# A change to a kernel

A Trainium2 kernel in raw Bass. Each change is traced through the code before it is run; then its result is given, and at the end why.

## The inputs

From the reference program:

~~~python
D_MODEL = 1024
BATCH = 1
SEQ = 1024
DEPTH = 2
N_META = 16
A_HEADS = 8
HEAD_DIM = 64
A_WIDTH = A_HEADS * HEAD_DIM
KV_RANK = 256
IDX_HEADS = 4
IDX_DIM = 64
TOPK_MAX = 256
Q_BLOCK = 128
ROPE_THETA = 500000.0
ROT_DIM = HEAD_DIM // 4
B_HEADS = 8
B_HEAD_DIM = 64
B_WIDTH = B_HEADS * B_HEAD_DIM
DECAY_LORA = 64
AAA_LORA = 64
MV_LORA = 32
GATE_LORA = 160
GN_EPS = 64e-5
FFN_HIDDEN = 4 * D_MODEL
NORM_EPS = 1e-6
A_COLS = A_WIDTH + KV_RANK + IDX_HEADS * IDX_DIM + IDX_DIM + IDX_HEADS
B_COLS = 3 * B_WIDTH + DECAY_LORA + AAA_LORA + GATE_LORA
IN_COLS = A_COLS + B_COLS
kernel_name = "hymba_dsa_rwkv7_hybrid_trunk"
~~~

The reference program's inputs, by name, type and shape:

~~~text
x: float32 [1, 1024, 1024]
meta_tokens: float32 [16, 1024]
norm_mix_pre: float32 [2, 1024]
norm_mix_post: float32 [2, 1024]
norm_ffn_pre: float32 [2, 1024]
norm_ffn_post: float32 [2, 1024]
w_in: float32 [2, 1024, 2916]
mu_shift: float32 [2, 1824]
kv_norm: float32 [2, 256]
w_uk: float32 [2, 256, 64]
w_uv: float32 [2, 256, 64]
idx_k_norm_g: float32 [2, 64]
idx_k_norm_b: float32 [2, 64]
time_w0: float32 [2, 512]
time_w2: float32 [2, 64, 512]
time_a0: float32 [2, 512]
time_a2: float32 [2, 64, 512]
time_g2: float32 [2, 160, 512]
time_k_k: float32 [2, 512]
time_k_a: float32 [2, 512]
time_r_k: float32 [2, 512]
ln_x_w: float32 [2, 512]
ln_x_b: float32 [2, 512]
w_in_vmix: float32 [1, 1024, 32]
mu_vmix: float32 [1, 32]
time_v0: float32 [1, 512]
time_v2: float32 [1, 32, 512]
w_o: float32 [2, 1024, 1024]
w_up: float32 [2, 1024, 4096]
w_down: float32 [2, 4096, 1024]
~~~

## The kernel

This version passes the check below. Parts that the changes do not touch are left out, as marked.

~~~python
from contextlib import ExitStack, contextmanager
import numpy as np
import concourse.bass as bass
from concourse import mybir
F32 = mybir.dt.float32
I32 = mybir.dt.int32
U8 = mybir.dt.uint8
ALU = mybir.AluOpType
ACT = mybir.ActivationFunctionType
P = 128
D = 1024
KT = D // P
SEQ, META = 1024, 16
T = SEQ + META
DEPTH = 2
SLICES, SW = 3, 348
W = SLICES * SW
CH = 64
NCH = -(-T // CH)
ZW = NCH * CH
HEAD = 64
TOPK = 256
# ... lines 23 to 25 left out
QB = 128
NQB = -(-T // QB)
FIRST_SEL = TOPK // QB
NSEL = NQB - FIRST_SEL
RING = 4
NEG = -1.0e30
MASKED = -3.0e38
NORM_EPS, GN_EPS = 1e-6, 64e-5
DECAY = float(np.exp(-0.5))
LEVELS = 6
Z_MISC, Z_KI, Z_QI, Z_C, Z_Q, Z_R, Z_K, Z_V, Z_LORA, Z_XG = 0, 1, 2, 4, 6, 10, 14, 18, 22, 23
NZ = 24
# ... lines 38 to 45 left out
CONSTS = dict(ident=P, ones=P, blockmean=P, rot=P, causal=P, strict=P, inv0=P, inv0t=P,
              levels=(LEVELS - 1) * P, incl=CH, nincl=CH, reset=ZW, bits=31, eps=2)
# ... lines 48 to 51 left out
AUX = dict(w2a2=512, g2a=512, g2b=512, uk=2 * P, uv=2 * HEAD, cos=W, sin=W)
# ... lines 53 to 56 left out
ARENA = KT * W + MT_FFN * W
U0, Z0 = 0, KT * W
SC0 = Z0 + NZ * ZW
SEL_W = [min(P * (b + 1), T) for b in range(NQB)]
SC_AT = [sum(SEL_W[FIRST_SEL:b]) for b in range(NQB)]
TAIL0 = SC0 + sum(SEL_W[FIRST_SEL:])
HID0 = KT * W
assert TAIL0 + 1 + W <= ARENA
X_S0 = U0
X_Y0 = Z0 + Z_Q * ZW
X_A0 = Z0 + Z_QI * ZW
X_KK0 = SC0
MIX0 = Z0 + Z_R * ZW
H0 = MIX0 + KT * W
SQ0 = H0 + KT * W
KEY0 = U0
VAL0 = KEY0 + W
SM0 = VAL0 + NQB * HEAD
# ... lines 75 to 81 stand in the diff
              [ARENA, ARENA + 2 * W]]
    sizes = dict(kap0=512, kap1=512, bh=512, kh=512, vh=512, km=512, bm=512, vm=512, abt=512, akt=512, m=512, mt=512,
                 x=512, off=512, u=512, s=512, ep0=4 * (CH + 1), ep1=4 * (CH + 1), en=256,
                 rt0=256, rt1=256, lb=256, lk=256)
    at = {}
    for name, n in sizes.items():
        space = next(s for s in spaces if s[0] + n <= s[1])
        at[name] = space[0]
        space[0] += n
    return at
CB = chunk_buffers()
def constants():
# ... lines 94 to 100 left out
    put("ident", (row == col))
    put("ones", np.ones((P, P)))
    put("blockmean", same / HEAD)
    rot = np.zeros((P, P), np.float32)
    for h in (0, HEAD):
# ... lines 106 to 119 left out
    put("reset", np.broadcast_to(np.arange(ZW) % CH != 0, (P, ZW)))
    put("bits", np.broadcast_to((1 << np.arange(30, -1, -1)).astype(np.int32), (P, 31)).copy().view(np.float32))
    put("eps", np.broadcast_to(np.array([NORM_EPS, GN_EPS], np.float32), (P, 2)))
    inv = (500000.0 ** (-np.arange(0, 16, 2) / 16)).astype(np.float32)
    ang = (np.arange(T, dtype=np.float32)[:, None] * inv[None]).astype(np.float64)
# ... lines 125 to 129 left out
class Tally:
    def __init__(self, eng, sems, **credit):
        self.eng, self.sems, self.n, self.i, self.per = eng, sems, dict(credit), None, {}
    def value(self, name, more=0):
        n = self.n[name] + more
        return self.i * self.per.get(name, 0) + n if self.i is not None and self.per.get(name, 0) else n
    def next(self, name, more=1):
        self.n[name] = self.n.get(name, 0) + more
        return self.value(name)
    def skip(self, name, more):
        self.n[name] = self.n.get(name, 0) + more
    @contextmanager
    def loop(self, times, **per):
# ... lines 143 to 149 left out
        for name, n in self.n.items():
            was = start.get(name, 0)
            assert n - was == per.get(name, 0), (name, n - was, per.get(name, 0))
            self.n[name] = was + times * (n - was)
def trunk(nc, h_in, units, small, params, consts, rope, out):
    with ExitStack() as ctx:
        def sb(name, cols, dt=F32):
            return ctx.enter_context(nc.sbuf_tensor(name, [P, cols], dt))
        arena = sb("arena", ARENA)
# ... lines 159 to 163 left out
        wi = sb("wi", 4 * NQB)
        stat = sb("stat", 32)
        omka = sb("omka", 4)
        ps = ctx.enter_context(nc.psum_tensor("ps", [P, 8, 512], F32))
        h_dram = nc.dram_tensor("h_scratch", (KT, P, W), F32, kind="Internal").ap()
        att_dram = nc.dram_tensor("att_scratch", (P, 4, W), F32, kind="Internal").ap()
        v_dram = nc.dram_tensor("vfirst_scratch", (4, P, T), F32, kind="Internal").ap()
        names = (
            "dve_done", "act_done",
            "consts_in", "small_in", "h_loaded", "h_stored", "v_stored", "v_in", "att_stored", "att_in",
            "out_stored",
            "unit_done",
            "tile_out", "z_ready",
# ... lines 177 to 184 stand in the diff
            "post_in", "post_ready", "vmix_ready")
        S = {n: ctx.enter_context(nc.semaphore(n)) for n in names}
        landed = [ctx.enter_context(nc.semaphore(f"unit_landed{k}")) for k in range(RING)]
        block = ctx.enter_context(nc.Block())
        def tile(base, k=0, n=W, stride=W):
            return arena[:, base + k * stride:base + k * stride + n]
        def four(base, n, stride=ZW):
            return arena[:, base:base + 4 * stride].rearrange("p (g n) -> p g n", n=stride)[:, :, 0:n]
        def z(j, n=W):
            return tile(Z0, j, n, ZW)
        def thirds(ap):
            return ap.rearrange("p (s n) -> p s n", s=SLICES)
        def banks(b):
            return ps[:, b:b + SLICES, 0:SW]
# ... lines 199 to 205 left out
        def cb(name, n):
            at = CB[name]
            return arena[:, at:at + n] if at < ARENA else ax("cos", at - ARENA, n)
        def cb4(name, n=P):
            return cb(name, 4 * n).rearrange("p (g n) -> p g n", g=4)
        def bank4(b, n=P, c0=0):
            return ps[:, b, c0:c0 + 4 * n].rearrange("p (g n) -> p g n", g=4)
        def over4(ap):
            return ap.unsqueeze(1).broadcast_to([P, 4, ap.shape[1]])
        ident = const("ident")
        eps_norm, eps_gn = const("eps")[:, 0:1], const("eps")[:, 1:2]
        stage = arena[:, TAIL0:TAIL0 + 1 + W]
        rstd = arena[:, TAIL0:TAIL0 + W]
        junk = [arena[:, TAIL0 + 1048 + 264 * j:TAIL0 + 1048 + 264 * (j + 1)].bitcast(U8) for j in range(3)]
        mask01 = arena[:, TAIL0:TAIL0 + 2 * P]
# ... lines 221 to 225 left out
        key = tile(KEY0)
        val = arena[:, VAL0:VAL0 + NQB * HEAD].rearrange("p (b d) -> p b d", d=HEAD)
        sm = [tile(SM0, j) for j in range(3)]
        pt = [arena[:, PT0 + j * NQB * P:PT0 + (j + 1) * NQB * P].rearrange("p (b q) -> p b q", q=P)
              for j in range(2)]
        osb = arena[:, OSB0:OSB0 + 4 * P]
        att_t = arena[:, ATT0:ATT0 + 4 * P].rearrange("p (g q) -> p g q", g=4)
        flat = ps[:, :, :].rearrange("p b n -> p (b n)")
        relu = [arena[:, Z0 + NZA * ZW + 512 * j:Z0 + NZA * ZW + 512 * (j + 1)] for j in range(4)]
        yv = lambda g, n=W: tile(X_Y0, g, n, ZW)
        def sc(b):
            a = SC0 + SC_AT[b]
            return arena[:, a:a + SEL_W[b]]
        def rows(b):
            return min(QB, T - b * QB)
        def slice_(s):
# ... lines 242 to 248 stand in the diff
            for k in range(RING):
                sp.dma_start(ring[:, k * D:(k + 1) * D], units[k]).then_inc(landed[k], 16)
            with sp.Fori(1, DEPTH * UNITS // RING) as i:
                for k in range(RING):
                    sp.wait_ge(S["unit_done"], i * RING + (k + 1 - RING))
                    sp.dma_start(ring[:, k * D:(k + 1) * D],
                                 units[bass.ds(i * RING + k, 1)].rearrange("a p n -> (a p) n")).then_inc(landed[k], 16)
        @block.gpsimd
        def _(pool):
            w = Tally(pool, S)
            def dma(o, i, name):
                nc.gpsimd.dma_start(o, i).then_inc(S[name], 16)
            dma(cst[:, :], consts, "consts_in")
            dma(prm[:, :], params, "consts_in")
            for k in range(KT):
                dma(h_at(k), h_in[k], "h_loaded")
            for l in range(DEPTH):
                dma(ax("w2a2", 0, NA_ - 2 * W), small[l], "small_in")
                dma(ax("cos", 0, 2 * W), rope, "small_in")
                if l:
                    pool.wait_ge(S["h_ready"], w.next("h_ready"))
                    for k in range(KT):
                        dma(h_dram[k], h_at(k), "h_stored")
                    pool.wait_ge(S["h_stored"], w.next("h_stored", 16 * KT))
                pool.wait_ge(S["z_all"], w.next("z_all"))
                if l == 0:
                    for g in range(4):
# ... lines 276 to 281 stand in the diff
                    pool.wait_ge(S["attn_done"], w.next("attn_done"))
                    for g in range(4):
                        dma(tile(X_KK0, g, T, ZW), v_dram[g], "v_in")
                pool.wait_ge(S["att_stored"], w.next("att_stored", 16 * NQB))
                pool.wait_ge(S["rwkv_done"], w.next("rwkv_done"))
                dma(four(X_A0, T), att_dram[:, :, 0:T], "att_in")
# ... lines 288 to 290 left out
                for k in range(KT):
                    dma(h_at(k), h_dram[k] if l else h_in[k], "h_loaded")
                pool.wait_ge(S["h_ready"], w.next("h_ready"))
                for k in range(KT):
                    dma(h_dram[k], h_at(k), "h_stored")
                pool.wait_ge(S["h_stored"], w.next("h_stored", 16 * KT))
                pool.wait_ge(S["down_out"], w.next("down_out"))
                for k in range(KT):
                    dma(h_at(k), h_dram[k], "h_loaded")
            pool.wait_ge(S["h_ready"], w.next("h_ready"))
            for k in range(KT):
                dma(out[k], h_at(k), "out_stored")
            pool.wait_ge(S["out_stored"], w.next("out_stored", 16 * KT))
        @block.tensor
        def _(pe):
            w = Tally(pe, S)
            mm = nc.tensor.matmul
            def project(count, rhs, first, group=1):
                tiles_in = max(2, RING // group)
                visits = tiles_in * group // RING
                with w.loop(count // tiles_in, tile_out=tiles_in) as i:
                    for j in range(tiles_in):
                        pe.wait_ge(S["tile_out"], w.next("tile_out"))
                        b = SLICES * (j % 2)
                        for g in range(group):
                            u = j * group + g
                            pe.wait_ge(landed[u % RING], i * (16 * visits) + 16 * ((first + u) // RING + 1))
                            for k in range(KT):
                                for s in range(SLICES):
                                    ins = mm(ps[:, b + s, 0:SW],
# ... lines 321 to 324 left out
            def norm_sums(count, sq):
                for k in range(count):
# ... lines 327 to 330 left out
                    ins.then_inc(S["sq_used"], 1)
# ... lines 332 to 339 left out
            def pe_chunk(w, odd):
# ... lines 341 to 390 left out
                for half in range(2):
                    pe.wait_ge(S["u_out"], w.next("u_out"))
                    for g in pairs(half):
# ... lines 394 to 398 left out
                        ins = mm(y, u_[:, g], lb[:, g], start=False, stop=True)
# ... lines 400 to 407 left out
            for l in range(DEPTH):
# ... lines 409 to 413 left out
                pe.wait_ge(S["tile_out"], w.value("tile_out", 2))
# ... lines 415 to 418 left out
                for b in range(NQB):
                    n = rows(b)
                    ins = nc.tensor.transpose(ps[0:n, 6, 4 * b:4 * b + 4], z(Z_MISC)[64:68, b * QB:b * QB + n],
                                              ident[64:68, 64:68])
                ins.then_inc(S["wi_ready"], 1)
                pe.wait_ge(S["idx_in"], w.next("idx_in"))
                for j, (b, k0, kn, h) in enumerate(logits):
                    pe.wait_ge(S["relu_ready"], w.next("relu_ready"))
                    r, n = HEAD * (h % 2), rows(b)
                    mm(ps[0:n, j % 4, 0:kn], z(Z_QI + h // 2)[r:r + HEAD, b * QB:b * QB + n],
                       z(Z_KI)[r:r + HEAD, k0:k0 + kn], start=True, stop=True).then_inc(S["logit_ready"], 1)
                pe.wait_ge(S["relu_ready"], w.value("relu_ready", 4))
                project(NZ - NZA, lambda k: tile(U0, k), base + NZA)
                pe.wait_ge(S["tile_out"], w.value("tile_out", 2))
                for s in range(SLICES):
                    for k in range(2):
                        mm(ps[:, s, 0:SW], ax("uk", k * P, P), z(Z_C + k)[:, slice_(s)],
                           start=(k == 0), stop=(k == 1))
                for b in range(NQB):
                    n = rows(b)
                    for k in range(2):
                        ins = mm(ps[0:n, 3 + b // 8, (b % 8) * HEAD:(b % 8 + 1) * HEAD],
                                 z(Z_C + k)[:, b * QB:b * QB + n], ax("uv", k * HEAD, HEAD),
                                 start=(k == 0), stop=(k == 1))
# ... lines 443 to 489 stand in the diff
                    nonlocal njob
                    pe.wait_ge(S["lora_out"], w.next("lora_out"))
                    b = SLICES * (njob % 2)
                    for s in range(SLICES):
                        ins = mm(ps[:, b + s, 0:SW], a, x[:, slice_(s)], start=True, stop=True)
                    ins.then_inc(S["lora_ready"], 1)
# ... lines 496 to 503 left out
                pe.wait_ge(S["lora_out"], w.value("lora_out", 2))
                for g in range(4):
                    pe.wait_ge(S["kk_out"], w.next("kk_out"))
# ... lines 507 to 509 left out
                for g in range(4):
# ... lines 511 to 514 left out
                    for s in range(SLICES):
                        mm(ps[:, 3 + s, 0:SW], ax("g2a")[:, c], z(Z_XG)[:, slice_(s)], start=True, stop=False)
                        ins = mm(ps[:, 3 + s, 0:SW], ax("g2b")[0:32, c], z(Z_MISC)[0:32, slice_(s)],
# ... lines 518 to 521 left out
                project(KT, lambda k: tile(X_A0, k, W, ZW) if k < 4 else yv(k - 4), base + NZ)
# ... lines 523 to 525 left out
                project(MT_FFN, lambda k: tile(U0, k), base + NZ + KT)
                pe.wait_ge(S["hid_ready"], w.next("hid_ready"))
                project(KT, lambda k: tile(HID0, k), base + NZ + KT + MT_FFN, group=FFN // D)
                norm_sums(KT, sq_at)
        @block.scalar
        def _(act):
            w = Tally(act, S)
# ... lines 533 to 542 stand in the diff
                    act.wait_ge(S["sq_used"], w.next("sq_used"))
                    go(sq[k % 2], src(k), ACT.Square).then_inc(S["sq_ready"], 1)
                act.wait_ge(S["sq_used"], w.value("sq_used", 2))
                go(thirds(rstd), banks(0), ACT.Sqrt, bias=eps_norm, scale=1.0 / n).then_inc(S["root_ready"], 1)
            def copies(count, dst, func=ACT.Copy, group=1):
                with w.loop(count // 2, unit_done=2 * group, tile_out=2) as i:
                    for j in range(2):
                        act.wait_ge(S["unit_done"], w.next("unit_done", group))
                        go(thirds(dst(i * 2 + j)), banks(SLICES * j), func).then_inc(S["tile_out"], 1)
                        w.skip("tile_out", 1)
            def z_copies(count):
                with w.loop(count // 2, unit_done=2, tile_out=2, z_ready=2):
                    for j in range(2):
                        act.wait_ge(S["unit_done"], w.next("unit_done"))
                        act.wait_ge(S["z_ready"], w.next("z_ready"))
                        go(thirds(stage[:, 1:1 + W]), banks(SLICES * j), ACT.Copy).then_inc(S["tile_out"], 1)
                        w.skip("tile_out", 1)
            def act_factors(w, i, odd):
                cs = four(X_S0, ZW)[:, :, bass.ds(i * CH, CH)]
                go(cb4("ep%d" % odd, CH + 1)[:, :, 1:], cs, ACT.Exp, scale=-DECAY)
                go(cb4("en", CH), cs, ACT.Exp, scale=DECAY).then_inc(S["exp_ready"], 1)
            def act_chunk(w, i, odd, last=False):
                act.wait_ge(S["pairs_ready"], w.next("pairs_ready"))
                go(cb4("vm"), bank4(2), ACT.Copy)
                go(cb4("km"), bank4(4), ACT.Copy)
                go(cb4("bm"), bank4(5), ACT.Copy, scale=-1.0).then_inc(S["km_out"], 1)
# ... lines 569 to 571 left out
                for n in range(1, LEVELS):
                    for half in range(2):
                        act.wait_ge(S["x_ready"], w.next("x_ready"))
                        go(cb("x", 512)[:, 256 * half:256 * (half + 1)], ps[:, half, 0:256],
                           ACT.Copy).then_inc(S["x_out"], 1)
                for ready, dst, b, done in (("w_ready", "x", (0, 1), "w_out"), ("u_mm", "u", (2, 5), "u_out")):
                    for half in range(2):
                        act.wait_ge(S[ready], w.next(ready))
                        go(cb(dst, 512)[:, 256 * half:256 * (half + 1)], ps[:, b[half], 0:256],
                           ACT.Copy).then_inc(S[done], 1)
                act.wait_ge(S["s_ready"], w.next("s_ready", 2))
                go(four(X_Y0, ZW)[:, :, bass.ds(i * CH, CH)], bank4(3, CH), ACT.Copy).then_inc(S["y_out"], 1)
            act.wait_ge(S["consts_in"], 32)
            for l in range(DEPTH):
# ... lines 586 to 591 left out
                act.wait_ge(S["z_ready"], w.value("z_ready", 1))
                squares(2, lambda k: z(Z_C + k), zsq, KV)
                act.wait_ge(S["var_ready"], w.next("var_ready"))
                go(thirds(z(21)), banks(SLICES), ACT.Sqrt, bias=eps_norm, scale=1.0).then_inc(S["root_ready"], 1)
                for j, (b, k0, kn, h) in enumerate(logits):
                    act.wait_ge(S["logit_ready"], w.next("logit_ready"))
                    act.wait_ge(S["relu_used"], w.next("relu_used"))
                    go(relu[j % 4][0:rows(b), 0:kn], ps[0:rows(b), j % 4, 0:kn], ACT.Relu).then_inc(S["relu_ready"], 1)
                z_copies(NZ - NZA)
                act.wait_ge(S["kv_ready"], w.next("kv_ready"))
                go(thirds(key), banks(0), ACT.Copy).then_inc(S["act_done"], 1)
                go(val[:, 0:8, :], ps[:, 3, :].rearrange("p (b d) -> p b d", d=HEAD), ACT.Copy)\
# ... lines 604 to 627 stand in the diff
                go(z(Z_XG), z(Z_XG), ACT.Sigmoid).then_inc(S["act_done"], 1)
                act.wait_ge(S["act_done"], w.next("act_done"))
                go(z(Z_MISC)[0:32], z(Z_MISC)[0:32], ACT.Sigmoid).then_inc(S["act_done"], 1)
                act.wait_ge(S["act_done"], w.next("act_done"))
                act.sem_inc(S["lora_in"], 1)
                outs = [(dst, name, g) for g in range(4) for dst, name in ((X_S0, "w0"), (X_A0, "a0"))]
                outs += [(X_Y0, "v0", g) for g in range(4)] if l else []
                for j, (dst, name, g) in enumerate(outs):
                    act.wait_ge(S["lora_ready"], w.next("lora_ready"))
                    go(thirds(tile(dst, g, W, ZW)), banks(SLICES * (j % 2)), ACT.Sigmoid,
                       bias=par(l, name, g), scale=1.0).then_inc(S["lora_out"], 1)
                    w.skip("lora_out", 1)
                act.wait_ge(S["kk_sq"], w.next("kk_sq"))
                go(four(X_Y0, W), four(X_Y0, W), ACT.Sqrt).then_inc(S["root_ready"], 1)
# ... lines 642 to 648 left out
                for g in range(4):
                    act.wait_ge(S["var_ready"], w.next("var_ready"))
                    go(thirds(tile(X_S0, 1)), banks(SLICES), ACT.Sqrt, bias=eps_gn, scale=1.0)\
                        .then_inc(S["root_ready"], 1)
                copies(KT, lambda k: arena[:, bass.ds(k * W + MIX0, W)])
                act.wait_ge(S["tile_out"], w.value("tile_out"))
# ... lines 655 to 657 left out
                act.wait_ge(S["h_stored"], w.next("h_stored", 16 * KT * (1 if l == 0 else 2)))
                copies(MT_FFN, lambda k: arena[:, bass.ds(k * W + HID0, W)], ACT.Relu)
                copies(KT, lambda k: arena[:, bass.ds(k * W + U0, W)], group=FFN // D)
                act.wait_ge(S["tile_out"], w.value("tile_out"))
                act.sem_inc(S["down_out"], 1)
                squares(KT, f_at, sq_at, D)
# ... lines 664 to 670 stand in the diff
            def do(ins):
                ins.then_inc(S["dve_done"], 1)
                dve.wait_ge(S["dve_done"], w.next("dve_done"))
            def scale_all(l, count, src, dst, gain, root=None):
                dve.wait_ge(S["root_ready"], w.next("root_ready"))
                do(v.reciprocal(rstd, rstd))
                for k in range(count):
                    do(v.scalar_tensor_tensor(dst(k), src(k), par(l, gain, k), rstd, ALU.mult, ALU.mult))
            def z_tile(l, j):
                dve.wait_ge(S["tile_out"], w.next("tile_out"))
                dst = arena[:, bass.ds(j * ZW + Z0, W)]
                do(v.tensor_tensor(dst, stage[:, 0:W], stage[:, 1:1 + W], ALU.subtract))
                v.scalar_tensor_tensor(dst, dst, prm[:, bass.ds(j + (l * NP_ + PCOL["mu"]), 1)],
                                              stage[:, 1:1 + W], ALU.mult, ALU.add).then_inc(S["z_ready"], 1)
                dve.wait_ge(S["z_ready"], w.next("z_ready"))
            def ropes(tiles_, tmp):
                dve.sem_inc(S["rot_in"], 1)
                for j, x in enumerate(tiles_):
                    if j + 1 < len(tiles_):
                        dve.sem_inc(S["rot_in"], 1)
# ... lines 691 to 693 left out
                    do(v.tensor_tensor(x, x, tmp, ALU.add))
            count, pos, mag, cand, trial, acc = (sel[:, j * NSEL:(j + 1) * NSEL] for j in range(6))
            mag_i, cand_i, acc_i = mag.bitcast(I32), cand.bitcast(I32), acc.bitcast(I32)
            def count_ge():
                for b in range(FIRST_SEL, NQB):
                    j, n = b - FIRST_SEL, rows(b)
                    do(v.tensor_scalar(junk[j % 3][0:n, 0:SEL_W[b]], sc(b)[0:n], trial[0:n, j:j + 1], None,
                                       ALU.is_ge, ALU.add, accum_out=count[0:n, j:j + 1]))
            def first_step():
                do(v.memset(sel[:, :], 0.0))
                count_ge()
                do(v.tensor_scalar(acc, count, float(TOPK), None, ALU.is_ge))
                do(v.tensor_scalar(pos, acc, 2.0, -1.0, ALU.mult, ALU.add))
                do(v.memset(count[:, NSEL - 1:NSEL], float(T)))
            def bit_step(bit):
                bit_i = const("bits").bitcast(I32)[:, bass.ds(bit, 1)]
                do(v.tensor_tensor(cand_i, mag_i, bit_i.broadcast_to([P, NSEL]), ALU.bitwise_or))
                do(v.tensor_tensor(trial, cand, pos, ALU.mult))
                count_ge()
                do(v.tensor_scalar(acc, count, float(TOPK), 0.5, ALU.is_ge, ALU.subtract))
                do(v.tensor_tensor(trial, acc, pos, ALU.mult))
                do(v.tensor_scalar(acc_i, trial, 0.0, -1.0, ALU.is_gt, ALU.mult))
                do(v.scalar_tensor_tensor(mag_i, acc_i, bit_i, mag_i, ALU.bitwise_and, ALU.bitwise_or))
            def last_step():
                lo, hi = count.bitcast(I32), trial.bitcast(I32)
                do(v.tensor_scalar(lo, mag_i, 0xFFFF, None, ALU.bitwise_and))
                do(v.tensor_scalar(hi, mag_i, 16, None, ALU.logical_shift_right))
                do(v.tensor_scalar(lo, lo, 1.0, None, ALU.add))
                do(v.tensor_scalar(cand_i, lo, 16, None, ALU.logical_shift_right))
                do(v.tensor_tensor(hi, hi, cand_i, ALU.add))
                do(v.tensor_scalar(lo, lo, 0xFFFF, None, ALU.bitwise_and))
                do(v.tensor_scalar(hi, hi, 16, None, ALU.logical_shift_left))
                do(v.tensor_tensor(cand_i, hi, lo, ALU.bitwise_or))
# ... lines 727 to 743 stand in the diff
                dve.wait_ge(S["exp_ready"], w.next("exp_ready"))
                for name, src, f in (("kap%d" % odd, X_KK0, ep[:, :, 0:CH]), ("bh", X_A0, en),
                                     ("kh", Z0 + Z_K * ZW, en)):
                    for r in (0, HEAD):
                        v.tensor_tensor(cb4(name)[r:r + HEAD, :, r:r + CH], four(src, ZW)[r:r + HEAD, :, at],
                                        f[r:r + HEAD], ALU.mult)
                for r in (0, HEAD):
                    v.tensor_copy(cb4("vh")[r:r + HEAD, :, r:r + CH], four(Z0 + Z_V * ZW, ZW)[r:r + HEAD, :, at])
                v.tensor_tensor(cb4("rt%d" % odd, CH), four(Z0 + Z_R * ZW, ZW)[:, :, at], ep[:, :, 1:],
                                ALU.mult).then_inc(S["bd_ready"], 1)
            def over2(ap):
                return ap.unsqueeze(1).broadcast_to([P, 2, ap.shape[1]])
            def dve_chunk(w, i, odd, last=False):
                half2 = lambda name, half: cb4(name)[:, 2 * half:2 * half + 2]
                bank2 = lambda b0, b1, half: bank4(b1 if half else b0)[:, 0:2]
                level = [over2(const("levels")[:, j * P:(j + 1) * P]) for j in range(LEVELS - 1)]
                dve.wait_ge(S["pairs_ready"], w.next("pairs_ready"))
                for half in range(2):
                    m, mt, off, abt = (half2(n, half) for n in ("m", "mt", "off", "abt"))
                    if half == 0:
                        v.tensor_tensor(cb4("abt"), bank4(0), over4(const("strict")), ALU.mult)\
                            .then_inc(S["dve_done"], 1)
                        abt_done = w.next("dve_done")
                    v.tensor_tensor(m, bank4(1)[:, 2 * half:2 * half + 2], over2(const("inv0")), ALU.mult)\
                        .then_inc(S["dve_done"], 1)
                    m_done = w.next("dve_done")
                    dve.wait_ge(S["dve_done"], abt_done)
                    v.tensor_tensor(off, abt, level[0], ALU.mult)
                    dve.wait_ge(S["dve_done"], m_done)
                    v.tensor_tensor(m, m, over2(ident), ALU.add).then_inc(S["m_ready"], 1)
                    do(v.tensor_tensor(mt, abt, over2(const("inv0t")), ALU.mult))
                    v.tensor_tensor(mt, mt, over2(ident), ALU.add).then_inc(S["mt_ready"], 1)
# ... lines 776 to 800 left out
            for l in range(DEPTH):
                scale_all(l, KT, h_at, lambda k: tile(U0, k), "mix_pre")
                dve.sem_inc(S["u_ready"], 1)
# ... lines 804 to 812 left out
                dve.sem_inc(S["rot_in"], 1)
# ... lines 814 to 816 left out
                dve.sem_inc(S["rot_in"], 1)
                dve.wait_ge(S["root_ready"], w.next("root_ready"))
                do(v.reciprocal(z(21), z(21)))
                do(v.scalar_tensor_tensor(ki, ki, par(l, "ig"), z(21), ALU.mult, ALU.mult))
                do(v.tensor_scalar(ki, ki, par(l, "ib"), None, ALU.add))
                ropes([ki, z(Z_QI), z(Z_QI + 1)], z(20))
                dve.wait_ge(S["wi_ready"], w.next("wi_ready"))
                do(v.tensor_scalar(wi[:, 0:32], ps[:, 6, 0:32], 1.0 / 16, None, ALU.mult))
                do(v.tensor_scalar(wi[0:rows(8), 32:36], ps[0:rows(8), 6, 32:36], 1.0 / 16, None, ALU.mult))
                dve.sem_inc(S["idx_in"], 1)
                for j, (b, k0, kn, h) in enumerate(logits):
                    n = rows(b)
                    dve.wait_ge(S["relu_ready"], w.next("relu_ready"))
                    o, r, c = sc(b)[0:n, k0:k0 + kn], relu[j % 4][0:n, 0:kn], wi[0:n, 4 * b + h:4 * b + h + 1]
                    if h == 0:
                        ins = v.tensor_scalar(o, r, c, None, ALU.mult)
                    else:
                        ins = v.scalar_tensor_tensor(o, r, c, o, ALU.mult, ALU.add)
                    ins.then_inc(S["relu_used"], 1)
                    dve.wait_ge(S["relu_used"], 4 + l * len(logits) + j + 1)
                for b in range(FIRST_SEL, NQB):
                    n = rows(b)
                    d = sc(b)[0:n, b * QB:b * QB + n]
                    do(v.tensor_tensor(d, d, const("causal")[0:n, 0:n], ALU.add))
                do(v.memset(stage[:, 0:1], 0.0))
                first_step()
                with w.loop((NZ - NZA) // 2, tile_out=2, z_ready=2, dve_done=2 + 5 * (6 + NSEL)) as i:
# ... lines 844 to 848 left out
                    bit_step(i * 5 + 3)
                    bit_step(i * 5 + 4)
                dve.sem_inc(S["z_all"], 1)
                bit_step(30)
                last_step()
                dve.wait_ge(S["kv_out"], w.next("kv_out"))
# ... lines 855 to 890 stand in the diff
                    dve.wait_ge(S["lora_out"], 2 + 8 + 12)
                    vf, vv, gate = four(X_KK0, T), four(Z0 + Z_V * ZW, T), four(X_Y0, T)
                    do(v.tensor_tensor(vf, vf, vv, ALU.subtract))
                    do(v.tensor_tensor(vf, vf, gate, ALU.mult))
                    do(v.tensor_tensor(vv, vv, vf, ALU.add))
                else:
                    dve.wait_ge(S["lora_out"], 2 + 8)
                dve.wait_ge(S["att_stored"], 16 * NQB * (l + 1))
                do(v.memset(four(X_S0, ZW)[:, :, W:ZW], 0.0))
                do(v.memset(four(X_A0, ZW)[:, :, W:ZW], 0.0))
                for g in range(4):
                    kk = tile(X_KK0, g, ZW, ZW)
                    do(v.tensor_scalar(kk, z(Z_K + g, ZW), par(l, "kk", g), None, ALU.mult))
                    do(v.tensor_tensor(yv(g), kk[:, 0:W], kk[:, 0:W], ALU.mult))
                    dve.sem_inc(S["kk_in"], 1)
                do(v.tensor_scalar(omka[:, :], par(l, "ka", 0, 4), -1.0, 1.0, ALU.mult, ALU.add))
                for g in range(4):
                    s = tile(X_S0, g, ZW, ZW)
                    do(v.tensor_tensor_scan(s, const("reset"), s, 0.0, ALU.mult, ALU.add))
                for g in range(4):
                    dve.wait_ge(S["kk_ready"], w.next("kk_ready"))
                    v.tensor_scalar(thirds(yv(g)), banks(SLICES * (g % 2)), float(HEAD), 1e-24, ALU.mult, ALU.max).then_inc(S["dve_done"], 1)
                    dve.wait_ge(S["dve_done"], w.next("dve_done"))
                    dve.sem_inc(S["kk_out"], 1)
                dve.sem_inc(S["kk_sq"], 1)
                dve.wait_ge(S["root_ready"], w.next("root_ready"))
                kk4, y4, a4, k4 = four(X_KK0, W), four(X_Y0, W), four(X_A0, W), four(Z0 + Z_K * ZW, W)
                do(v.reciprocal(y4, y4))
                do(v.tensor_tensor(kk4, kk4, y4, ALU.mult))
                for g in range(4):
                    do(v.tensor_scalar(yv(g), tile(X_A0, g, W, ZW), par(l, "ka", g), omka[:, g:g + 1],
                                       ALU.mult, ALU.add))
# ... lines 923 to 928 left out
                dve.sem_inc(S["scan_ready"], 1)
                dve.sem_inc(S["rwkv_in"], 1)
                dve_operands(w, 0, 0)
                with w.loop(NCH // 2, exp_ready=2, pairs_ready=2, mx_ready=2 * (4 * LEVELS - 6), s_ready=4,
                            s_out=4, dve_done=2 * 7) as i:
# ... lines 934 to 937 left out
                dve.wait_ge(S["y_out"], w.value("y_out"))
                dve.sem_inc(S["rwkv_done"], 1)
                dve.sem_inc(S["post_in"], 1)
                for g in range(4):
# ... lines 942 to 945 left out
                    dve.sem_inc(S["post_in"], 1)
                    do(v.scalar_tensor_tensor(t2, z(Z_R + g), par(l, "rk", g), z(Z_K + g), ALU.mult, ALU.mult))
                    dve.wait_ge(S["root_ready"], w.next("root_ready"))
                    dve.sem_inc(S["post_in"], 1)
# ... lines 950 to 955 left out
                    if g < 3:
                        dve.sem_inc(S["post_in"], 1)
# ... lines 958 to 960 left out
                dve.sem_inc(S["mix_ready"], 1)
                w.skip("tile_out", KT)
# ... lines 963 to 966 left out
                dve.sem_inc(S["h_ready"], 1)
                scale_all(l, KT, h_at, lambda k: tile(U0, k), "ffn_pre")
                dve.sem_inc(S["u_ready"], 1)
                with w.loop(MT_FFN, tile_out=1, dve_done=1) as i:
                    dve.wait_ge(S["tile_out"], w.next("tile_out"))
                    x = arena[:, bass.ds(i * W + HID0, W)]
                    do(v.tensor_tensor(x, x, x, ALU.mult))
                dve.sem_inc(S["hid_ready"], 1)
                w.skip("tile_out", KT)
# ... lines 976 to 979 left out
                dve.sem_inc(S["h_ready"], 1)
# ... lines 981 to 1032 left out
~~~

## The check

Each version is built for the chip and then run in the instruction-level simulator with its race detector on. The run must end, and the outputs must be finite and agree with the reference within bounds. A version can fail by a data race, a semaphore race, a deadlock, NaN or inf, wrong values, a read of memory that it has not written, or a refusal by the build. The simulator fills memory that was never written with NaN and refuses most reads of bytes that still belong to an earlier tile.

## Change 1, to the kernel above

~~~diff
--- before.py
+++ after.py
@@ -75,7 +75,8 @@
 PT0 = SM0 + 3 * W
 OSB0 = PT0 + 2 * NQB * P
 ATT0 = OSB0 + 4 * P
-assert ATT0 + 4 * P <= Z0
+QX0 = ATT0 + 4 * P
+assert QX0 + P <= Z0
 def chunk_buffers():
     spaces = [[X_S0 + 4 * ZW, Z0], [Z0 + Z_KI * ZW, Z0 + (Z_KI + 1) * ZW],
               [Z0 + Z_LORA * ZW, Z0 + (Z_LORA + 1) * ZW], [X_KK0 + 4 * ZW, ARENA],
@@ -177,8 +178,8 @@
             "sq_ready", "sq_used", "root_ready", "u_ready", "h_ready", "mix_ready", "hid_ready", "down_out",
             "rot_in", "rot_ready", "var_ready", "wi_ready", "wi_out", "c_ready",
             "idx_in", "logit_ready", "relu_ready", "relu_used",
-            "kv_ready", "kv_out", "attn_in", "score_ready", "scores_free", "sm_ready", "prob_ready",
-            "pt_ready", "pt_out", "pv_ready", "osb_ready", "att_turned", "att_out", "attn_done", "z_all",
+            "kv_ready", "kv_out", "attn_in", "score_ready", "sm_ready", "prob_ready",
+            "pt_ready", "pt_out", "pv_ready", "osb_ready", "att_out", "mask_ready", "mask_spread", "attn_done", "z_all",
             "lora_in", "lora_ready", "lora_out", "kk_in", "kk_ready", "kk_out", "kk_sq",
             "rwkv_in", "scan_ready", "exp_ready", "bd_ready", "pairs_ready", "km_out", "m_ready", "mt_ready", "x_ready", "x_out",
             "mx_ready", "w_ready", "w_out", "u_mm", "u_out", "s_ready", "s_out", "y_out", "rwkv_done",
@@ -242,7 +243,11 @@
             return slice(s * SW, (s + 1) * SW)
         logits = [(b, k0, min(512, SEL_W[b] - k0), h) for b in range(FIRST_SEL, NQB)
                   for k0 in range(0, SEL_W[b], 512) for h in range(4)]
-        jobs = [(b, h) for b in range(NQB) for h in range(8)]
+        assert 8 * rows(NQB - 1) == P
+        packed = NQB - 1
+        jobs = [(b, h) for b in range(packed) for h in range(8)] + [(packed, 7)]
+        jrows = lambda b: P if b == packed else QB
+        qx = arena[:, QX0:QX0 + P]
         turns = lambda b: [(k0, min(4, b + 1 - k0)) for k0 in range(0, b + 1, 4)]
         @block.sync
         def _(sp):
@@ -276,6 +281,12 @@
                         dma(v_dram[g], z(Z_V + g, T), "v_stored")
                 for b in range(NQB):
                     n = rows(b)
+                    if b == packed - 1:
+                        pool.wait_ge(S["mask_ready"], w.next("mask_ready"))
+                        r = rows(packed)
+                        for h in range(1, 8):
+                            a = SC0 + SC_AT[packed]
+                            dma(arena[h * r:(h + 1) * r, a:a + T], sc(packed)[0:r], "mask_spread")
                     pool.wait_ge(S["att_out"], w.next("att_out"))
                     dma(att_dram[:, :, b * QB:b * QB + n], att_t[:, :, 0:n], "att_stored")
                 if l:
@@ -443,47 +454,58 @@
                 ins.then_inc(S["kv_ready"], 1)
                 rotate([key] + [z(Z_Q + j) for j in range(4)])
                 pe.wait_ge(S["attn_in"], w.next("attn_in"))
-                for u in range(len(jobs) + 2):
+                turned = 0
+                for u in range(len(jobs) + 3):
                     if u < len(jobs):
                         b, h = jobs[u]
-                        n, r = rows(b), HEAD * (h % 2)
-                        pe.wait_ge(S["scores_free"], w.next("scores_free"))
+                        n, r = jrows(b), HEAD * (h % 2)
+                        if u >= 2:
+                            pe.wait_ge(S["sm_ready"], w.next("sm_ready"))
                         for k0 in range(0, SEL_W[b], 512):
                             kn = min(512, SEL_W[b] - k0)
                             c = (u % 2) * SLICES * 512 + k0
-                            ins = mm(flat[0:n, c:c + kn], z(Z_Q + h // 2)[r:r + HEAD, b * QB:b * QB + n],
-                                     key[r:r + HEAD, k0:k0 + kn], start=True, stop=True)
+                            if b == packed:
+                                ins = mm(flat[:, c:c + kn], qx, key[:, k0:k0 + kn], start=True, stop=True)
+                            else:
+                                ins = mm(flat[0:n, c:c + kn], z(Z_Q + h // 2)[r:r + HEAD, b * QB:b * QB + n],
+                                         key[r:r + HEAD, k0:k0 + kn], start=True, stop=True)
                         ins.then_inc(S["score_ready"], 1)
                     if 1 <= u <= len(jobs):
                         b, h = jobs[u - 1]
-                        n = rows(b)
+                        n = jrows(b)
                         pe.wait_ge(S["prob_ready"], w.next("prob_ready"))
                         for k0, kc in turns(b):
                             pe.wait_ge(S["pt_out"], w.next("pt_out"))
                             for kb in range(k0, k0 + kc):
                                 kn = rows(kb)
-                                ins = nc.tensor.transpose(ps[0:kn, 6, (kb - k0) * P:(kb - k0) * P + n],
-                                                          sm[(u - 1) % 3][0:n, kb * P:kb * P + kn], ident[0:n, 0:n])
+                                ins = nc.tensor.transpose(
+                                    ps[0:kn, 5 + turned % 2, (kb - k0) * P:(kb - k0) * P + n],
+                                    sm[(u - 1) % 3][0:n, kb * P:kb * P + kn], ident[0:n, 0:n])
                             ins.then_inc(S["pt_ready"], 1)
-                    if u >= 2:
+                            turned += 1
+                    if u >= 3 and jobs[u - 3][1] == 7:
+                        b = jobs[u - 3][0]
+                        pe.wait_ge(S["osb_ready"], w.next("osb_ready"))
+                        pe.wait_ge(S["pt_out"], w.next("pt_out"))
+                        for g in range(1 if b == packed else 4):
+                            ins = nc.tensor.transpose(ps[:, 5 + turned % 2, g * P:(g + 1) * P],
+                                                      osb[:, g * P:(g + 1) * P], ident)
+                        ins.then_inc(S["pt_ready"], 1)
+                        turned += 1
+                    if 2 <= u < len(jobs) + 2:
                         b, h = jobs[u - 2]
-                        n = rows(b)
+                        n = jrows(b)
                         if u - 2 == len(jobs) - 1:
                             pe.wait_ge(S["pt_out"], w.value("pt_out", 1))
-                        if h == 0 and u > 2:
-                            pe.wait_ge(S["att_out"], w.next("att_out"))
+                        at = 0 if b == packed else h * HEAD
                         for kb in range(b + 1):
                             kn = rows(kb)
-                            ins = mm(ps[0:n, 7, h * HEAD:(h + 1) * HEAD], pt[u % 2][0:kn, kb, 0:n], val[0:kn, kb, :],
+                            ins = mm(ps[0:n, 7, at:at + HEAD], pt[u % 2][0:kn, kb, 0:n], val[0:kn, kb, :],
                                      start=(kb == 0), stop=(kb == b))
                         if h == 7:
                             ins.then_inc(S["pv_ready"], 1)
-                            pe.wait_ge(S["osb_ready"], w.next("osb_ready"))
-                            for g in range(4):
-                                ins = nc.tensor.transpose(ps[:, 7, g * P:g * P + n], osb[0:n, g * P:(g + 1) * P],
-                                                          ident[0:n, 0:n])
-                            ins.then_inc(S["att_turned"], 1)
-                pe.wait_ge(S["att_out"], w.next("att_out"))
+                w.skip("sm_ready", 2)
+                pe.wait_ge(S["pt_out"], w.value("pt_out", 2))
                 pe.wait_ge(S["lora_in"], w.next("lora_in"))
                 njob = 0
                 def lora(a, x):
@@ -533,10 +555,10 @@
             go = nc.scalar.activation
             nc.scalar.sem_inc(S["tile_out"], 2)
             nc.scalar.sem_inc(S["relu_ready"], 4)
-            nc.scalar.sem_inc(S["pt_out"], 1)
+            nc.scalar.sem_inc(S["pt_out"], 2)
             nc.scalar.sem_inc(S["lora_out"], 2)
             nc.scalar.sem_inc(S["y_out"], 1)
-            for name, n in (("tile_out", 2), ("relu_ready", 4), ("pt_out", 1), ("lora_out", 2)):
+            for name, n in (("tile_out", 2), ("relu_ready", 4), ("pt_out", 2), ("lora_out", 2)):
                 w.skip(name, n)
             def squares(count, src, sq, n):
                 for k in range(count):
@@ -604,24 +626,45 @@
                     .then_inc(S["act_done"], 1)
                 go(val[0:rows(8), 8, :], ps[0:rows(8), 4, 0:HEAD], ACT.Copy).then_inc(S["kv_out"], 1)
                 w.skip("act_done", 2)
-                for u in range(len(jobs) + 1):
+                turned = 0
+                for u in range(len(jobs) + 3):
                     if u < len(jobs):
                         b, h = jobs[u]
-                        n = rows(b)
+                        n = jrows(b)
+                        c = 8 * (b % 2) + (0 if b == packed else h)
                         act.wait_ge(S["sm_ready"], w.next("sm_ready"))
                         go(sm[u % 3][0:n, 0:SEL_W[b]], sm[u % 3][0:n, 0:SEL_W[b]], ACT.Exp, scale=-1.0,
                            bias=stat[0:n, 16 + u % 3:17 + u % 3],
-                           accum_out=stat[0:n, 8 * (b % 2) + h:8 * (b % 2) + h + 1]).then_inc(S["prob_ready"], 1)
-                    if u:
+                           accum_out=stat[0:n, c:c + 1]).then_inc(S["prob_ready"], 1)
+                    if 1 <= u <= len(jobs):
                         b, h = jobs[u - 1]
-                        n = rows(b)
+                        n = jrows(b)
                         for k0, kc in turns(b):
                             act.wait_ge(S["pt_ready"], w.next("pt_ready"))
                             kn = rows(k0 + kc - 1)
                             go(pt[(u - 1) % 2][0:kn, k0:k0 + kc, 0:n],
-                               ps[0:kn, 6, 0:kc * P].rearrange("p (k q) -> p k q", q=P)[:, :, 0:n],
+                               ps[0:kn, 5 + turned % 2, 0:kc * P].rearrange("p (k q) -> p k q", q=P)[:, :, 0:n],
                                ACT.Copy).then_inc(S["pt_out"], 1)
                             w.skip("pt_out", 1)
+                            turned += 1
+                    if u >= 3 and jobs[u - 3][1] == 7:
+                        b = jobs[u - 3][0]
+                        act.wait_ge(S["pt_ready"], w.next("pt_ready"))
+                        if b or l:
+                            act.wait_ge(S["att_stored"], 16 * (l * NQB + b))
+                        if b == packed:
+                            n = rows(b)
+                            heads = ps[:, 5 + turned % 2, 0:P].rearrange("p (g r q) -> p g r q", r=2, q=n)
+                            go(att_t[0:HEAD, :, 0:n], heads[0:HEAD, :, 0], ACT.Copy).then_inc(S["act_done"], 1)
+                            w.skip("act_done", 1)
+                            go(att_t[HEAD:P, :, 0:n], heads[HEAD:P, :, 1], ACT.Copy).then_inc(S["pt_out"], 1)
+                        else:
+                            go(att_t, bank4(5 + turned % 2), ACT.Copy).then_inc(S["pt_out"], 1)
+                        w.skip("pt_out", 1)
+                        act.wait_ge(S["act_done"], w.value("act_done"))
+                        act.wait_ge(S["pt_out"], w.value("pt_out"))
+                        act.sem_inc(S["att_out"], 1)
+                        turned += 1
                 act.wait_ge(S["attn_done"], w.next("attn_done"))
                 go(z(Z_LORA)[0:64], z(Z_LORA)[0:64], ACT.Tanh).then_inc(S["act_done"], 1)
                 act.wait_ge(S["act_done"], w.next("act_done"))
@@ -664,7 +707,7 @@
         @block.vector
         def _(dve):
             v = nc.vector
-            for name, n in (("z_ready", 1), ("sq_used", 2), ("relu_used", 4), ("scores_free", 2), ("kk_out", 2),
+            for name, n in (("z_ready", 1), ("sq_used", 2), ("relu_used", 4), ("kk_out", 2),
                             ("s_out", 2)):
                 nc.vector.sem_inc(S[name], n)
             w = Tally(dve, S, tile_out=2, relu_ready=4, z_ready=1, s_out=2, y_out=1)
@@ -727,17 +770,24 @@
                 do(v.tensor_scalar(acc_i, pos, 0.0, None, ALU.is_lt))
                 do(v.copy_predicated(mag_i, acc_i, cand_i))
                 do(v.tensor_tensor(mag, mag, pos, ALU.mult))
-            def make_mask(b):
+            def make_mask(b, step):
                 j, n, x = b - FIRST_SEL, rows(b), sc(b)[0:rows(b)]
                 eq, pre = z(Z_QI)[0:n, 0:SEL_W[b]], z(Z_QI + 1)[0:n, 0:SEL_W[b]]
-                t = mag[0:n, j:j + 1]
-                do(v.tensor_scalar(eq, x, t, None, ALU.is_equal))
-                do(v.tensor_scalar(x, x, t, None, ALU.is_gt, ALU.add, accum_out=count[0:n, j:j + 1]))
-                do(v.tensor_scalar(trial[0:n, j:j + 1], count[0:n, j:j + 1], -1.0, float(TOPK), ALU.mult, ALU.add))
-                do(v.tensor_tensor_scan(pre, eq, eq, 0.0, ALU.add, ALU.max))
-                do(v.scalar_tensor_tensor(eq, pre, trial[0:n, j:j + 1], eq, ALU.is_le, ALU.mult))
-                do(v.tensor_tensor(x, x, eq, ALU.add))
-                do(v.tensor_scalar(x, x, -NEG, NEG, ALU.mult, ALU.add))
+                t, above, left = (a[0:n, j:j + 1] for a in (mag, count, trial))
+                if step == 0:
+                    do(v.tensor_scalar(eq, x, t, None, ALU.is_equal))
+                if step == 1:
+                    do(v.tensor_scalar(x, x, t, None, ALU.is_gt, ALU.add, accum_out=above))
+                if step == 2:
+                    do(v.tensor_scalar(left, above, -1.0, float(TOPK), ALU.mult, ALU.add))
+                if step == 3:
+                    do(v.tensor_tensor_scan(pre, eq, eq, 0.0, ALU.add, ALU.max))
+                if step == 4:
+                    do(v.scalar_tensor_tensor(eq, pre, left, eq, ALU.is_le, ALU.mult))
+                if step == 5:
+                    do(v.tensor_tensor(x, x, eq, ALU.add))
+                if step == 6:
+                    do(v.tensor_scalar(x, x, -NEG, NEG, ALU.mult, ALU.add))
             def dve_operands(w, i, odd):
                 at = bass.ds(i * CH, CH)
                 ep, en = cb4("ep%d" % odd, CH + 1), cb4("en", CH)
@@ -855,36 +905,44 @@
                 ropes([key] + [z(Z_Q + j) for j in range(4)], z(Z_QI))
                 do(v.memset(mask01, 0.0))
                 do(v.tensor_copy(mask01[:, P:2 * P], const("causal")))
+                do(v.memset(qx, 0.0))
+                for r in (0, 1):
+                    do(v.tensor_copy(qx.rearrange("p (g r q) -> p g r q", g=4, r=2)[HEAD * r:HEAD * (r + 1), :, r],
+                                     four(Z0 + Z_Q * ZW, ZW)[HEAD * r:HEAD * (r + 1), :, packed * QB:T]))
                 dve.sem_inc(S["attn_in"], 1)
                 for u in range(len(jobs) + 2):
                     if u < len(jobs):
                         b, h = jobs[u]
-                        n, k = rows(b), SEL_W[b]
-                        if h == 0 and b >= FIRST_SEL:
-                            make_mask(b)
+                        n, k = jrows(b), SEL_W[b]
                         mask = mask01[0:n, (2 - 1 - b) * P:2 * P] if b < FIRST_SEL else sc(b)[0:n]
+                        if b == packed:
+                            dve.wait_ge(S["mask_spread"], w.next("mask_spread", 16 * 7))
                         dve.wait_ge(S["score_ready"], w.next("score_ready"))
                         c = (u % 2) * SLICES * 512
                         v.tensor_tensor_reduce(sm[u % 3][0:n, 0:k], flat[0:n, c:c + k], mask, -HEAD ** -0.5,
-                                                      3.0e38, ALU.add, ALU.min, stat[0:n, 16 + u % 3:17 + u % 3]).then_inc(S["dve_done"], 1)
-                        dve.wait_ge(S["dve_done"], w.next("dve_done"))
-                        nc.vector.sem_inc(S["sm_ready"], 1)
-                        nc.vector.sem_inc(S["scores_free"], 1)
+                                               3.0e38, ALU.add, ALU.min, stat[0:n, 16 + u % 3:17 + u % 3])\
+                            .then_inc(S["sm_ready"], 1)
+                        if FIRST_SEL <= b + 1 <= packed:
+                            make_mask(b + 1, h)
+                        if b + 1 == packed and h == 7:
+                            dve.sem_inc(S["mask_ready"], 1)
                     if u >= 2 and jobs[u - 2][1] == 7:
                         b = jobs[u - 2][0]
-                        n = rows(b)
                         dve.wait_ge(S["pv_ready"], w.next("pv_ready"))
-                        sums = stat[0:n, 8 * (b % 2):8 * (b % 2) + 8]
-                        do(v.reciprocal(sums, sums))
-                        v.tensor_tensor(osb[0:n].rearrange("p (h d) -> p h d", h=8),
-                                               ps[0:n, 7, :].rearrange("p (h d) -> p h d", h=8),
-                                               sums.unsqueeze(2).broadcast_to([n, 8, HEAD]), ALU.mult).then_inc(S["osb_ready"], 1)
-                        dve.wait_ge(S["osb_ready"], w.next("osb_ready"))
-                        dve.wait_ge(S["att_turned"], w.next("att_turned"))
-                        if b or l:
-                            dve.wait_ge(S["att_stored"], 16 * (l * NQB + b))
-                        v.tensor_copy(att_t[:, :, 0:n], bank4(7)[:, :, 0:n]).then_inc(S["att_out"], 1)
-                        dve.wait_ge(S["att_out"], w.next("att_out"))
+                        if b == packed:
+                            sums = stat[:, 8 * (b % 2):8 * (b % 2) + 1]
+                            do(v.reciprocal(sums, sums))
+                            v.tensor_scalar(osb[:, 0:P].rearrange("p (r d) -> p r d", r=2),
+                                            ps[:, 7, 0:HEAD].unsqueeze(1).broadcast_to([P, 2, HEAD]), sums, None,
+                                            ALU.mult).then_inc(S["osb_ready"], 1)
+                        else:
+                            sums = stat[:, 8 * (b % 2):8 * (b % 2) + 8]
+                            do(v.reciprocal(sums, sums))
+                            v.tensor_tensor(osb.rearrange("p (h d) -> p h d", h=8),
+                                            ps[:, 7, :].rearrange("p (h d) -> p h d", h=8),
+                                            sums.unsqueeze(2).broadcast_to([P, 8, HEAD]), ALU.mult)\
+                                .then_inc(S["osb_ready"], 1)
+                dve.wait_ge(S["att_stored"], 16 * (l + 1) * NQB)
                 dve.sem_inc(S["attn_done"], 1)
                 if l:
                     dve.wait_ge(S["v_in"], w.next("v_in", 64))
~~~

### Trace

1. Hunks in order.
 - Layout: `QX0 = ATT0 + 4 * P`, with an assertion against Z0.
 - Names: `scores_free`, `att_turned` leave; `mask_ready`, `mask_spread` arrive.
 - Jobs: the last block (16 rows) becomes one job `(packed, 7)` with 128 rows, row = 16h + q.
 - Pool: seven DMAs copy the mask rows of block 8 to partitions 16..127.
 - Tensor: score wait is `sm_ready` from u = 2; transposes alternate banks 5 and 6; output turn moves to u-3 using those banks; PV stays in bank 7.
 - Scalar: `pt_out` credit 2; it now writes `att_t` and increments `att_out`.
 - Vector: credits, `make_mask` cut into steps, `qx`, the packed scale, `attn_done` after `att_stored`.

2. Space. KEY0 = 0, W = 1044, VAL0 = 1044, SM0 = 1044 + 576 = 1620, PT0 = 1620 + 3132 = 4752, OSB0 = 4752 + 2304 = 7056, ATT0 = 7568, QX0 = 8080, end 8208. Z0 = 8·1044 = 8352. 8208 <= 8352 holds. T = 1040, NQB = 9, rows(8) = 16, and 8·16 = 128 satisfies the new assertion.

3. Score banks. c = (u%2)·1536, so job u uses banks 0-2 or 3-5. Widest k is 1040: columns 0..511, 512..1023, 1024..1039. Parity 1 therefore reaches bank 5 when SEL_W > 1024. SEL_W[7] = 1024 fills banks 3 and 4 only. Only block 8 is 1040 wide. Its job index is 64, which is even, so it uses banks 0, 1, 2. Does any score reach bank 5, now a transpose bank? No; odd u are blocks 0..7 with at most 1024 columns. Closed.

4. Score reuse. At u = 2 PE waits `sm_ready` >= 1, i.e. job 0's vector reduce has finished reading banks 0-2. At u the wait is u-1, so job u-2. There are 65 jobs; PE waits 63 times, then `w.skip("sm_ready", 2)` gives 65 for layer 1. In layer 1 the first two scores carry no wait; attn_in from vector stands before them, after the last layer's work. Banks 0-5 were then used by rotations, which vector consumed before `attn_in`. `sm_ready` is incremented only by vector in order; act and PE both wait on it. Values match a cumulative producer.

5. Vector without self wait. The reduce no longer waits on itself. It writes sm[u%3] and `stat[16+u%3]`, read by act through `sm_ready`. Who last touched sm[u%3]? Job u-3: act's Exp in place and PE's transposes. Does score_ready u order these? PE issues score u at iteration u, after iteration u-1 issued job u-2's transposes, hence u-3's transposes. PE matmuls complete in order, so score_ready for u implies transposes of job u-3 complete; these waited prob_ready u-3. So sm and stat are free. Next, make_mask steps follow on the same engine, with `do` waits.

6. make_mask ordering. Blocks b+1 from 2 to 8 get steps h = 0..6 after jobs (b, h); at h = 7 none. b+1 = 2 runs during block 1 jobs; 8 during block 7. The steps use z(Z_QI) and z(Z_QI+1) as eq and pre. Ropes used z(Z_QI) as tmp with `do`. Step 1 turns x to above-threshold, in place, with the count; step 5 adds eq; step 6 scales. Seven steps, h = 0..6; all done before (b+1, 0). Does another engine read those? The mask sc(b) is read by vector only, and the pool for block 8. The steps' `do` waits keep read-after-write. Is the mask of step 6 visible to the reduce? Its own wait closes it.

 dve_done accounting: the removed reduce increment took its own next along, so `w` stays matched.

7. `count`, `trial`: the steps use column j of each, and no other code runs between. Are the counts of the earlier `last_step`, with lo = count and hi = trial, finished? They precede. Closed.

8. mask_spread. mask_ready comes after (7,7), with step 6 of block 8 finished by `do` at h = 6. Pool waits mask_ready in the trip b == packed-1 = 7, after trips 0..6 of att_out. Trip 7 spreads first, then waits att_out for block 7. Vector waits mask_spread 112·(l+1) before job 64's reduce. Does that deadlock? Pool must finish trips 0..6: att_out for block 6, issued by act at u where jobs[u-3] = (6,7), index 55, so u = 58. Vector at u = 63 emits mask_ready. Act at u = 58 needs pt_ready of the turn, osb_ready of block 6 by vector at u = 57. All precede u = 64. Good.

 The destination `arena[h*16:(h+1)*16, a:a+T]` lies on partitions 16..127 of block 8's score columns, a = SC0 + SC_AT[8]. Those columns have width SEL_W[8] = 1040 = T. Did anything else use these partitions? SC0 to TAIL0 is the score region; block 8 logits write only rows 0..15. X_KK0 = SC0 is loaded by pool only behind the `att_out` waits, four tiles at stride 1088. SC_AT[8] = 384+512+640+768+896+1024 = 4224, so X_KK0's 4·1088 = 4352 overlaps by 128 columns. In layer 0 vector writes X_KK0 after attn_done; in layer 1, v_in DMAs follow attn_done. Mask reads are vector's own, before. Layer 1 spread against layer 0's uses: pool waited att_out and so on, and layer 1's mask_ready is far later. The source rows are only read by vector later. Closed.

9. Pool order in layer 1: before this change pool likewise waited attn_done after the loop b; `att_stored` DMAs are issued for b = 8 before `attn_done`. Vector waits att_stored 16·(l+1)·9 before attn_done. Pool issues trip 8 on att_out 9·(l+1), independent of attn_done. No cycle.

10. qx. Layout p (g r q): column g·32 + r·16 + q is head 2g+r = h, row 16h + q. Partitions 64r..64r+63 are copied from z(Z_Q+g) columns 1024..1039; zeros elsewhere. `mm(flat, qx, key[:, ...])` contracts 128 partitions: key holds the same key in both halves, since the former code read key[r:r+HEAD] for either half. Zeros remove the other half. Shapes: [64, 4, 16] against four(...)[64 rows, :, 1024:1040] = [64,4,16]. four slices to n = ZW = 1088 first. `[:, :, r]` on a 4-D view gives [64,4,16]. qx region 8080..8208 was formerly within U0; all U readers finished, since z_all and `kv_ready` postdate project. `key` in the same region relies on the same: PE reads of U precede kv_ready.

11. Transposes. PE turn t uses bank 5 + t%2; wait pt_out. Act credit 2: turn t waits value t+1 <= 2 + (copies done), so copies >= t-1, i.e. turn t-2 drained. Act bank 5 + turned%2 in same order? PE at iteration u: job u-1 turns, then output turn for u-3. Act at u: Exp u, job u-1 copies, then output copy. Same order. Turns per layer: blocks 0..3: 1 turn × 8 jobs = 32; 4..7: 2 × 8 = 64; block 8: 9 blocks → 3. Output turns 9. Sum 108, even, and each restarts with turned = 0. PE ending wait `value("pt_out", 2)` drains all; then does the count of w.n stay consistent? value does not advance. Good.

12. Bank 5/6 prior use: ropes may use banks 3-5; vector consumed all before attn_in. wi in bank 6 was read before. Val copies at 3 and 4 are before kv_out. Scores of blocks at odd u use banks 3, 4 only, so 5 has no neighbour.

13. PV wait. PV for job u-2 at iteration u needs pt[u%2] copied. Former wait came implicitly: the pt_out wait of later turns. With credit 1, waiting turn t meant turn t-1 copied. With credit 2, turn t waits only for t-2 copied. At iteration u, PE has waited for turns of job u-1 (at least one), plus maybe an output turn. For job u-1 with one turn t (blocks 0..3): its wait guarantees turns up to t-2 copied. Job u-2's turn is t-1 when no output turn intervenes. So is turn t-1 copied? Take u = 2: job 0's turn 0 waits pt_out >= 1, job 1's turn 1 waits >= 2, both met by the credit. Then PV of job 0 reads `pt[0]`. Is there any other wait on act having copied job 0? `prob_ready` for job 1 is waited at u = 2: prob_ready >= 2. Act's order at u: Exp u then copies of u-1. Exp 1 precedes copy of job 0 at u = 1. So prob_ready 2 does not imply copy 0. sm_ready is vector's. Thus the printed PE wait sequence at u = 2 is: sm_ready >= 1, score 2, prob_ready >= 2, pt_out >= 2 (the credit), transpose 1, then PV 0, with `val` and `pt[0]` reads and no wait on pt_out >= 3. `if u - 2 == len(jobs) - 1` only covers the last.

14. Could act be ordered otherwise? Copy 0 waits pt_ready 1, given by PE at u = 1. Act: Exp 0, Exp 1, then copy 0 on `pt_out`. prob_ready 2 fires at completion of Exp 1; copy 0 follows it. PE then transposes sm[1] and starts PV 0 with pt[0] possibly still being written. Nothing orders them: a read-after-write between act and PE on SBUF.

15. For blocks 4..7, job u-1 has two turns t, t+1; the second waits t-1 copied, which covers job u-2's last turn. So blocks 4..7 close, and the exposure lies in blocks 0..3, on nearly every trip. At u = 3, turn 2 waits pt_out >= 3, copy 0 done, while PV 1 needs copy 1: open again. At the tail, PV 64 is covered by the explicit wait.

16. Does score u's `sm_ready` help? At u = 2 it is vector finishing job 0, unrelated. Does pt WAR close? Copy of job u into pt[u%2] against PV u-2: PE's pt_ready for turn of job u at iteration u+1 follows PV u-2 at iteration u; in order. Fine.

17. Remaining: osb. Vector writes osb for block b after pv_ready; prior turn read it: pv_ready of b+1 follows that PE transpose. Bank 7: PV of (b+1, 0) at u = index+2, while output turn of b at u-3 in the same iteration precedes it and waits osb_ready, so vector's bank 7 read is done. att_t waits att_stored. The packed osb [128, 64] doubled, transposed to give head dims on both halves; heads view picks r by half. Reasonable. sums column 8·(8%2)+0 = 0 matches c = 0.

18. Forecast: the credit raised to two loosens the wait that ordered PV after the pt copy, in blocks 0..3. It is met at u = 2 of layer 0, ahead of anything else. A stale first pt read could also give wrong data, but the race detector reports the unordered pair first.

Verdict before the run: it fails with a data race (chance of passing: 7 in 100).

### Result

The version failed with a data race.

~~~text
RaceCondition: Single-core race (core 0)
WRITE(arena) without proper synchronization with prior op READ(arena) which is PE instruction #727, but this WRITE is only synchronized with PE instructions through #724.
Prior Instruction I-750 :  PE Matmult out=[dt.float32@ps_set+3584:[[4096, 128], [1, 64]]] in=[dt.float32@arena_set+1044:[[41760, 128], [1, 64]], dt.float32@arena_set+4752:[[41760, 128], [1, 128]]] start_tensor_calc=True stop_tensor_calc=True tile_size=(128, 128) tile_position=(0, 0) 
Current Instruction I-6001 : ACT Activation wait:S[pt_ready]>=1 out=[dt.float32@arena_set+4752:[[41760, 128], [1, 128]]] in=[dt.float32@ps_set+2560:[[4096, 128], [1, 128]], 0, 1, 0] func=ActivationFunctionType.Copy  update:S[pt_out]++1
~~~

## Trying a fix

Step 13 found this. PE #727 is the first PV product of job 0: it writes bank 7 (`ps` 3584) and reads `pt[0]` at 4752. ACT I-6001, waiting `pt_ready` >= 1, copies bank 5 (2560) there. With `pt_out` credit 2, no PE wait covers that copy.

~~~diff
--- before.py
+++ after.py
@@ -455,4 +455,5 @@
                 rotate([key] + [z(Z_Q + j) for j in range(4)])
                 pe.wait_ge(S["attn_in"], w.next("attn_in"))
+                copied = []
                 turned = 0
                 for u in range(len(jobs) + 3):
@@ -484,4 +485,5 @@
                             ins.then_inc(S["pt_ready"], 1)
                             turned += 1
+                        copied.append(w.value("pt_out", 2))
                     if u >= 3 and jobs[u - 3][1] == 7:
                         b = jobs[u - 3][0]
@@ -496,6 +498,5 @@
                         b, h = jobs[u - 2]
                         n = jrows(b)
-                        if u - 2 == len(jobs) - 1:
-                            pe.wait_ge(S["pt_out"], w.value("pt_out", 1))
+                        pe.wait_ge(S["pt_out"], copied[u - 2])
                         at = 0 if b == packed else h * HEAD
                         for kb in range(b + 1):
~~~

If t is a job's last turn, `copied` holds t + 3: the credit of 2 plus t + 1 copies. Each PV now follows its own copies, the tail included, and both banks stay in use. Act makes those copies in iteration u-1 from work PE issued by then, so no cycle appears. Later turns wait for smaller counts, which is harmless. The remaining risk is a second fault in the mask spread, `qx` or the packed output, hidden by this early race; their counts and ranges agree on recount. Chance of passing: 84 in 100.

The patched version passed the check.

The pass confirms that the per-job wait cures the fault in both layers, though the patched version was not run on a chip. The wait adds no more order than needed: it asks only for the copies of the job whose PV follows. The credit of 2 and the two transpose banks stay; given up is only a PV product started before its own copies. No other printed reader of `pt` needs mending. The try's `Later turns wait for smaller counts` is false: at least turn t + 1 is issued before the PV wait for t + 3, so the earliest turn after it is t + 2, which itself asks for t + 3. No later turn asks for less, and the new wait does no harm to them.

## Why change 1 failed

The rule comes from the Trainium skill's architecture overview: engines synchronise only through semaphores, and unsynced access to the same memory is a real hazard. Before the change the credit of 1 protected these lines: job u-1's first turn could not start before job u-2's last copy was done, and PV of job u-2 came after that turn. A chip could multiply stale `pt` bytes, so it could be harmed too (not run).

The trace in hindsight. Step 13 decided it, with step 14 showing that `prob_ready` 2 precedes copy 0. The pair was met at u = 2 in layer 0, as forecast, though the checker took PE's read before ACT's write.

Step 7's `no other code runs between` is false as written: the jobs' reduces now run between the mask steps, and the step closes only because they do not touch `count` or `trial`.

Step 8's `v_in DMAs follow attn_done` does not follow from the printed lines. The pool's only printed `attn_done` wait stands under `if l:`, so unless a left-out line advances its count it asks for 1, which layer 0 already gave. The `att_out` waits of all nine blocks before it are what put those DMAs after the mask reads.

Steps 4 and 12 rested on left-out rotation lines for the earlier use of banks 0 to 5. The patched version keeps the `qx`, `mask_spread`, bank 5/6 and `sm_ready` changes, so the simulator accepts those accesses; that settles nothing about the chip.

To carry over. When a change raises the credit of a buffer semaphore, check each later reader that had relied on the tighter count to know that data was written, not only the reuse of the buffer.
